# A change to a kernel

A Trainium2 kernel in raw Bass. Each change is traced through the code before it is run; then its result is given, and at the end why.

## The inputs

From the reference program:

~~~python
D_MODEL = 1024
BATCH = 1
SEQ = 256
DEPTH = 1
MOBA_HEADS = 8
MOBA_HEAD_DIM = 64
MOBA_WIDTH = MOBA_HEADS * MOBA_HEAD_DIM
MOBA_ROT_DIM = MOBA_HEAD_DIM // 4
MOBA_BLOCK = 256
MOBA_TOPK = 3
MOBA_Q_CHUNK = 128
MLA_HEADS = 8
MLA_NOPE = 64
MLA_ROPE = 32
MLA_V = 64
MLA_Q_LORA = 384
MLA_KV_LORA = 256
MLA_WIDTH = MLA_HEADS * MLA_V
MLA_Q_BLOCK = 128
ROPE_THETA = 500000.0
D_FF = 4 * D_MODEL
EPS = 1e-6
IN_WIDTH = 3 * MOBA_WIDTH + MLA_Q_LORA + MLA_KV_LORA + MLA_ROPE + 2 * D_MODEL
DEPTH_2 = 2
N_MIXERS = 2
HG_HEADS = 8
HG_DK = D_MODEL // HG_HEADS
HG_DV = D_MODEL // HG_HEADS
HG_KDIM = HG_HEADS * HG_DK
HG_VDIM = HG_HEADS * HG_DV
HG_CHUNK = 64
N_HGRN = (DEPTH_2 + 1) // 2
LRU_WIDTH = D_MODEL
LRU_BLOCKS = 4
LRU_BW = LRU_WIDTH // LRU_BLOCKS
CONV_WIDTH = 4
LRU_C = 8.0
N_LRU = DEPTH_2 // 2
D_FF_2 = ((8 * D_MODEL // 3 + 255) // 256) * 256
_drawn_inputs = setup_inputs
def setup_inputs(seed=0):
    out = dict(first_inputs(seed))
    for name, value in second_inputs(seed + 1).items():
        if name != "x":
            out[name + "_2"] = value
    return out
def setup_inputs(seed=0):
    import zlib
    import numpy as np
    out = dict(_drawn_inputs(seed))
    spreads = {}
    factors = {'b_gate': 8.0,
     'norm_mix_2': 3.044,
     'norm_ffn_2': 4.676,
     'norm_final_2': 8.176,
     'hgrn_lb_2': 8.0,
     'hgrn_norm_2': 7.107,
     'lru_conv_b_2': 14.922,
     'lru_ba_2': 64.0,
     'lru_bx_2': 64.0}
    for name, (base, spread) in spreads.items():
        noise = np.random.default_rng([zlib.crc32(name.encode()), seed]).standard_normal(out[name].shape)
        drawn = base * np.exp(spread * noise) if base else spread * noise
        out[name] = __import__('jax').numpy.asarray(drawn.astype(out[name].dtype))
    for name, factor in factors.items():
        out[name] = (out[name] * factor).astype(out[name].dtype)
    return out
~~~

## The kernel

This version passes the check below. Parts that the changes do not touch are left out, as marked.

~~~python
import numpy as np
import concourse.bass as bass
from concourse import mybir
from contextlib import ExitStack
F32 = mybir.dt.float32
F32R = mybir.dt.float32r
I32 = mybir.dt.int32
U8 = mybir.dt.uint8
ALU = mybir.AluOpType
ACT = mybir.ActivationFunctionType
AX = mybir.AxisListType.X
EPS = 1e-6
# ... lines 13 to 31 left out
    for col, width in ((1536, 384), (1920, 288), (0, 512), (512, 512)):
# ... lines 33 to 74 left out
def lay_chunk(w, key):
    if key[0] == "a":
        _, name, col, width, k, n = key
        return w[name][128 * k:128 * (k + n), col:col + width].reshape(n, 128, width).transpose(1, 0, 2)
    if key[0] == "s":
        _, pairs, kt = key
        return np.concatenate([w[name][:, 128 * f:128 * f + 128].reshape(kt, 128, 128).transpose(1, 0, 2)
                               for name, f in pairs], axis=1)
    if key[0] == "d":
        _, name, j = key
# ... lines 85 to 87 left out
def program(nc, x_d, pos_d, w_d, cols_d, rows_d, const_d, out_d):
    NRAW, NHL = 3, 4
    chunks = chunk_list()
# ... lines 91 to 96 stand in the diff
        return [at[("a", name, col, width, k, min(group, kt - k))] for k in range(0, kt, group)]
    def pair_at(name, a, b, kt=8):
        return at[("s", ((name, a), (name, b)), kt)]
    def d_at(name, j):
        return at[("d", name, j)]
    STAGES = ("pre_mlp", "mix0", "ffn0", "mix1", "ffn1")
    FLIP = numbered(*[("mix", t, g) for t in (0, 1) for g in (0, 1)],
                    *[(k, t, 0) for t in (0, 1) for k in ("cq", "ck")],
                    *[(k, t, 0) for t in (0, 1) for k in ("mq", "mk")],
                    *[("lq", t, g) for t in (0, 1) for g in (0, 1)],
                    *[(s, t, g) for s in ("merged", "pre_mlp", "mix0", "heads", "ffn0", "mix1", "ffn1")
# ... lines 108 to 118 stand in the diff
                    ("a", 0), ("b", 0), ("a", 1), ("b", 1), "w_out", "pre_mlp", "w_down", "mix0", ("hg", 1), ("hg", 2),
                    ("hg", 3), "hgrn_w_out", "ffn0", "ffn_out0", "mix1", "lru_w_out", "ffn1", "ffn_out1")
# ... lines 121 to 128 stand in the diff
    MLPS = (("relu", 16), ("glu0", 11), ("glu1", 11))
    HID = numbered(*[(s, j) for s, n in MLPS for j in range(n)])
    GLU = numbered(*[(s, j) for s, n in MLPS[1:] for j in range(n)])
# ... lines 132 to 135 left out
    with ctx:
        def sb(name, shape, dt=F32):
            return ctx.enter_context(nc.sbuf_tensor(name, shape, dt))
        def sem(name):
            return ctx.enter_context(nc.semaphore("s_" + name))
        raw = sb("raw", [128, NRAW, 2048])
        wH = sb("wH", [128, NHL, 2048], F32R)
        wL = sb("wL", [128, NHL, 2048], F32R)
        xr = sb("xr", [128, 2, 1024])
        xn = sb("xn", [128, 2, 1024])
# ... lines 146 to 148 left out
        bc = sb("bc", [128, 1024])
        ident = sb("ident", [128, 128])
        amask = sb("amask", [128, 384])
        hmask = sb("hmask", [128, 8, 128], U8)
# ... lines 153 to 167 stand in the diff
        scored, score_in, maxed, exped, scaled = (sem(n) for n in ("scored", "score_in", "maxed", "exped", "scaled"))
        p_flip, p_in, mixed, o_hi, o_lo = (sem(n) for n in ("p_flip", "p_in", "mixed", "o_hi", "o_lo"))
        gated, gate_done, branch_a, branch_b, merged_done = (
            sem(n) for n in ("gated", "gate_done", "branch_a", "branch_b", "merged"))
        relued, summed, hid_in, hid_hi, hid_lo, glu_sig, glu_mul = (
            sem(n) for n in ("relued", "summed", "hid_in", "hid_hi", "hid_lo", "glu_sig", "glu_mul"))
        bound_act, bound_dve = sem("bound_act"), sem("bound_dve")
# ... lines 175 to 179 left out
        y_gelu, conv, u_hi, u_lo, gate_sig, gate_x = (
            sem(n) for n in ("y_gelu", "conv", "u_hi", "u_lo", "gate_sig", "gate_x"))
        tanh_in, exp_in, root_in, fade, decay, scan_out, h_hi, h_lo = (
            sem(n) for n in ("tanh_in", "exp_in", "root_in", "fade", "decay", "scan_out", "h_hi", "h_lo"))
        act = (aH, aL)
        stat = [0]
        def stats(n):
# ... lines 187 to 193 stand in the diff
        lbt, ct = stats(40), stats(48)
        mx, e0, e1, lb, om = (lbt[:, 8 * i:8 * i + 8] for i in range(5))
        nl, z, w1, lw, c4, c8 = (ct[:, 8 * i:8 * i + 8] for i in range(6))
        posi = FF[:, 0:2].bitcast(I32)
# ... lines 198 to 203 stand in the diff
        va = FF[:, 0:1024].rearrange("p (t n) -> p t n", t=2)
        mqT = FF[:, 1024:2048].rearrange("p (k t) -> p k t", k=4)
        mkT = FF[:, 2048:3072].rearrange("p (k t) -> p k t", k=4)
        vb = FF[:, 3072:4096].rearrange("p (t n) -> p t n", t=2)
        gates = FF[:, 4096:8192].rearrange("p (t n) -> p t n", t=2)
# ... lines 209 to 224 left out
        bc2 = FF[:, 13824:14848]
        merged = xn
# ... lines 227 to 233 left out
        K = FF[:, 2048:4096].rearrange("p (h t) -> p h t", h=8)
        E0 = FF[:, 4096:6144]
        E1 = FF[:, 6144:7168]
        V = FF[:, 7168:9216].rearrange("p (t n) -> p t n", t=2)
        G = FF[:, 9216:11264].rearrange("p (t n) -> p t n", t=2)
        AC = FF[:, 11264:13312].rearrange("p (h t) -> p h t", h=8)
# ... lines 240 to 254 left out
        U_BANK, Y_BANK, G_BANK = (4, 5, 0, 1), (2, 3, 0, 6), (6, 4, 6, 4)
# ... lines 256 to 332 left out
        def _(e):
            own = [0]
            def mean_power(key, inv):
                n = 8 if key[0] == "heads" else 1
                out = power[key]
                ss = head_ss[key[1]] if key[0] == "heads" else sum_sq[key]
                own[0] += 1
                e.tensor_scalar(out, ss, inv, EPS, ALU.mult, ALU.add).then_inc(pool_own, 1)
# ... lines 341 to 361 stand in the diff
                n = 1024 // (2 * hs)
                for g in range(2):
# ... lines 364 to 374 left out
                        e.tensor_tensor(EE[lev % 2][g][:, 0:n], e2[:, :, 0], e2[:, :, 1], ALU.mult).then_inc(hg_k, 1)
            for t in range(2):
# ... lines 377 to 385 stand in the diff
            def lru_decay(n):
                e.wait_ge(fade, n + 1)
                e.tensor_scalar(RG[n], RG[n], -1.0, 1.0, ALU.mult, ALU.add).then_inc(decay, 1)
            for n in (0, 2):
                lru_gated(n)
                lru_gated(n + 1)
# ... lines 392 to 413 stand in the diff
                pv = ps[0:width, bank, 0:128 * n].rearrange("p (k t) -> p k t", t=128)
                e.activation(dst[0][:, 4 * g:4 * g + n, TOK[t]], pv, ACT.Copy).then_inc(flip_hi, 1)
            def copy(dst, bank, width):
                e.activation(dst, ps[:, bank, 0:width], ACT.Copy).then_inc(copied, 1)
# ... lines 418 to 429 stand in the diff
            e.wait_ge(half, HALF["cq"])
            copy(cq[:, 0, :], 0, 384)
            e.wait_ge(used, at["a", "w_in", 1536, 384, 4, 4] + 1)
# ... lines 433 to 435 left out
            e.activation(cs, ab, ACT.Sin, scale=-1.0, bias=consts[:, 1:2]).then_inc(roped, 1)
            split(6)
            e.wait_ge(half, HALF["ck"])
            copy(ckr[:, 0, :], 2, 288)
            e.wait_ge(used, at["a", "w_in", 1920, 288, 4, 4] + 1)
            copy(ckr[:, 1, :], 3, 288)
# ... lines 442 to 448 stand in the diff
            copy(qk[:, 0, 0:512], 0, 512)
            e.wait_ge(used, at["a", "w_in", 0, 512, 4, 4] + 1)
# ... lines 451 to 518 left out
            for t in range(2):
                e.wait_ge(gated, 7 + t)
                e.activation(gates[:, t, :], gates[:, t, :], ACT.Sigmoid).then_inc(gate_done, 1)
# ... lines 522 to 539 stand in the diff
                from_flip((name, 1, 0), act, 4, 4)
                from_flip((name, 1, 1), act, 5, 4)
                e.wait_ge(half, HALF[name])
                copy(to_tile(0), 6, 512)
                split(s1)
                e.wait_ge(used, chunk + 1)
                copy(to_tile(1), 7, 512)
# ... lines 547 to 657 left out
            def no_wait(t):
                return None
# ... lines 660 to 743 left out
            stage("ffn1", None, no_wait, "ffn_first1", a_at("ffn_first1", 0, 512, 8)[1], 133, 135,
                  lambda t: xn[:, t, 0:512])
# ... lines 746 to 753 stand in the diff
            def split(upto):
# ... lines 755 to 762 stand in the diff
                own[0] += 1
                instruction.then_inc(dve_own, 1)
            def settle():
                e.wait_ge(dve_own, own[0])
            def low_half(dst, src, high):
                return e.tensor_tensor(dst, src, high.bitcast(F32), ALU.subtract)
            def from_flip(key, dst, bank, n):
                _, t, g = key
                pv = ps[:, bank, 0:128 * n].rearrange("p (k t) -> p k t", t=128)
# ... lines 772 to 784 stand in the diff
            def rotate(v1, v2, heads, width, start, tmp, last):
                c, s = table(cs, heads, width, start), table(sn, heads, width, start)
                n = 2 * heads * width
# ... lines 788 to 793 left out
                settle()
                linked(e.tensor_tensor(v1, v1, b, ALU.subtract))
                e.tensor_tensor(v2, v2, a, ALU.add).then_inc(last, 1)
# ... lines 797 to 807 stand in the diff
            e.wait_ge(small_in, 80)
            linked(e.tensor_copy(hmask[:, :, :].rearrange("p l t -> p (l t)"), mtmp0))
            linked(e.tensor_copy(posf, posi))
# ... lines 811 to 818 left out
            src = ang
            for part in (PI_1, PI_2, PI_3):
                linked(e.scalar_tensor_tensor(rr, nn, -part, src, ALU.mult, ALU.add))
                settle()
                src = rr
# ... lines 824 to 831 left out
                e.scalar_tensor_tensor(s, s, power["lat", n], bc[:, g0:g0 + width], ALU.mult, ALU.mult
                                       ).then_inc(lat, 1)
# ... lines 834 to 904 left out
            def merge(n, t):
# ... lines 906 to 922 left out
                e.tensor_tensor(d, d, mtmp[:, t, :], ALU.add).then_inc(merged_done, 1)
# ... lines 924 to 926 left out
            merge(1, 0)
# ... lines 928 to 964 stand in the diff
                if piece == 0:
                    linked(e.tensor_tensor(mx, l0, l1, ALU.max))
                    settle()
                    e.tensor_tensor(e0, l0, mx, ALU.subtract).then_inc(bound_dve, 1)
                    e.tensor_tensor(e1, l1, mx, ALU.subtract).then_inc(bound_dve, 1)
# ... lines 970 to 1003 left out
            for j in range(16):
# ... lines 1005 to 1008 left out
                else:
# ... lines 1010 to 1014 left out
                    e.wait_ge(summed, SUMMED["relu", j])
                    e.scalar_tensor_tensor(q, pre[j % 2], 0.0, pre[j % 2], ALU.max, ALU.mult).then_inc(hid_in, 1)
                e.wait_ge(hid_in, j + 1)
                e.wait_ge(hid_hi, HID["relu", j])
                low_half(hid[j % 4][1], q, hid[j % 4][0]).then_inc(hid_lo, 1)
                if j == 2:
                    split(37)
# ... lines 1022 to 1028 stand in the diff
                c = slice(h, h + 1)
                e.wait_ge(hg_sig, 3 * h + 3)
# ... lines 1031 to 1033 left out
                e.tensor_scalar(E[:, h, :], E[:, h, :], om[:, c], lb[:, c], ALU.mult, ALU.add).then_inc(hg_in, 1)
# ... lines 1035 to 1110 left out
            def gated_mlp(layer):
# ... lines 1112 to 1116 left out
                for j in range(11):
# ... lines 1118 to 1134 left out
                    e.wait_ge(hid_hi, HID[name, j])
# ... lines 1136 to 1148 stand in the diff
            stage("mix1", None, out_done_wait("ffn_out0", 10), 117)
            def lru_conv(n):
                if n < 2:
                    e.wait_ge(turn, TURN["mix1", 1])
# ... lines 1153 to 1233 left out
            stage("ffn1", None, out_done_wait("lru_w_out", 3), 133)
            gated_mlp(1)
# ... lines 1236 to 1251 stand in the diff
                return e.matmul(out, lhs[0], rhs[0], start=False, stop=stop)
            def a_part(w, width, lhs, t, k, j0, j1, kt, bank):
                h, l = w
                for j in range(j0, j1):
                    c = slice(j * width, (j + 1) * width)
                    last = mm3(ps[:, bank, 0:width], (lhs[0][:, k + j, TOK[t]], lhs[1][:, k + j, TOK[t]]),
                               (h[:, c], l[:, c]), k + j == 0, k + j == kt - 1)
                return last
            def s_part(i, rhs, outs, kt=8):
                h, l = weights(i)
                for n, out in enumerate(outs):
                    for k in range(kt):
                        c = slice((kt * n + k) * 128, (kt * n + k + 1) * 128)
                        last = mm3(out, (h[:, c], l[:, c]), (rhs[0][:, k, :], rhs[1][:, k, :]), k == 0, k == kt - 1)
                last.then_inc(used, 1)
            def wide_part(i, banks):
                h, l = weights(i)
                for n, b in enumerate(banks):
# ... lines 1270 to 1273 left out
                    for k in range(8):
                        last = e.matmul(ps[:, b, 0:256], l[:, cs[k]], aH[:, k, :], start=False, stop=k == 7)
# ... lines 1276 to 1286 stand in the diff
                    last = e.transpose(ps[0:width, bank, 128 * j:128 * j + 128], src(j), ident[:, :])
                last.then_inc(flip, 1)
# ... lines 1289 to 1294 left out
            ck = a_at("w_in", 1536, 384, 8)
# ... lines 1296 to 1309 left out
            def a_tile(ck, width, lhs, kt, bank, free=None):
                for t in range(2):
                    if free is not None:
                        free(t)
                    for n, i in enumerate(ck):
                        w = held(i) if t else weights(i)
                        last = a_part(w, width, lhs, t, 4 * n, 0, min(4, kt - 4 * n), kt, bank + t)
# ... lines 1317 to 1451 left out
            def project(name, source, amid):
                flipped(source, 0)
                for j in range(3):
                    d_part(weights(d_at(name, j)), 0, act, 2 * j, j == 0, False)
# ... lines 1456 to 1462 stand in the diff
                        e.wait_ge(normed, NORM[name, t, g])
                        if t:
                            flipped(name, 0, g)
                        flips(xn_rows(t, g), 4, 4 + g)
# ... lines 1467 to 1475 stand in the diff
            def projected(name, source):
                def rest(beside):
                    flipped(source, 1)
                    for j in range(4):
                        if j == 3:
                            beside()
                        d_part(held(d_at(name, j)), 1, act, 2 * j, j == 0, j == 3).then_inc(used, 1)
                return rest
            def down_last(name, mlp, n):
                for j in range(n - 4, n):
# ... lines 1486 to 1488 left out
                    last = d_part(w, 0, hid[j % 4], 0, False, j == n - 1)
                last.then_inc(half, 1)
                def rest(beside):
# ... lines 1492 to 1496 left out
            def down(name, mlp, j):
                w = weights(d_at(name, j))
                e.wait_ge(hid_hi, HID[mlp, j])
                e.wait_ge(hid_lo, HID[mlp, j])
                d_part(w, 0, hid[j % 4], 0, j == 0, False)
                d_part(w, 1, hid[j % 4], 0, j == 0, False).then_inc(used, 1)
            def turned(name, outs):
                for t in range(2):
                    e.wait_ge(copied, COPY[name, t])
# ... lines 1506 to 1512 stand in the diff
                    if n == 3:
                        e.wait_ge(copied, COPY["pre_mlp", 1])
                    elif n > 3:
                        e.wait_ge(summed, SUMMED["relu", n - 2])
                    wide_part(pair_at("w_up", 2 * n, 2 * n + 1), (wide_bank(n), wide_bank(n) + 1))
                if j == 0:
# ... lines 1519 to 1529 stand in the diff
                elif h >= 4:
                    e.wait_ge(hg_sig, 3 * (h - 4) + 3)
                    e.wait_ge(hg_in, 3 * (h - 4) + 1)
                s_part(pair_at("hgrn_w_in", h, 8 + h), act, two(up_bank(h)))
            def level(g, lev):
# ... lines 1535 to 1545 left out
                for h in range(4):
                    for blk in range(2):
                        c = 256 * (h % 2) + 128 * blk
                        last = e.matmul(ps[:, b0 + h // 2, c:c + 128], K[:, 4 * g + h, TOK[blk]],
                                        Q[:, 4 * g + h, TOK[blk]], start=True, stop=True)
                last.then_inc(leveled, 1)
            def hg_piece(f):
                n, c, t = f // 4 + 1, f % 4 // 2, f % 2
                b = 2 if n % 2 else 0
# ... lines 1555 to 1561 stand in the diff
                if t:
                    last.then_inc(used, 1)
                elif c:
                    last.then_inc(half, 1)
# ... lines 1566 to 1570 left out
            def mix_v(t):
                for g in range(2):
# ... lines 1573 to 1580 left out
                    for h in range(4 * g, 4 * g + 4):
# ... lines 1582 to 1585 left out
                        last = e.matmul(o, AC[:, h, TOK[t]], V[:, t, c], start=not t, stop=True)
                    last.then_inc(head_out, 1)
            mix_v(0)
            for g in range(2):
# ... lines 1590 to 1592 left out
                for h in range(4):
                    last = e.matmul(ps[:, b0, 128 * h:128 * h + 128], K[:, 4 * g + h, 0:128],
# ... lines 1595 to 1604 left out
            def gated_mlp(layer, stage_name):
# ... lines 1606 to 1608 left out
                for j in range(1, 11):
                    for f in (2 * j, 2 * j + 1):
                        if f == 3:
                            e.wait_ge(copied, COPY[stage_name, 1])
                        elif f > 3:
                            e.wait_ge(summed, SUMMED[name, f - 2])
                        if f > 2:
# ... lines 1616 to 1622 stand in the diff
            rest = gated_mlp(0, "ffn0")
            stage("mix1", ("lru_w_in", 1024, 512, 8), rest)
            def lru_in(f, bank):
                s_part(pair_at("lru_w_in", f, f + 1), act, two(bank))
            def lru_gate(n):
# ... lines 1628 to 1638 left out
                for m in range(2):
                    for fo in range(2):
                        for k in range(2):
                            w0 = (2 * m + k) * 256 + 128 * fo
                            c = slice(w0, w0 + 128)
                            last = mm3(ps[:, G_BANK[n] + m, 256 * fo:256 * fo + 256], (h[:, c], l[:, c]),
                                       (u[0][:, k, :], u[1][:, k, :]), k == 0, k == 1)
                last.then_inc(used, 1)
            def lru_down(n, t):
                return d_part(held(d_at("lru_w_out", n)), t, hP[n % 3], 0, n == 0, n == 3)
            def lru_ready(n):
                weights(d_at("lru_w_out", n))
# ... lines 1651 to 1657 stand in the diff
            lru_in(14, U_BANK[3])
# ... lines 1659 to 1677 left out
            def rest(beside):
# ... lines 1679 to 1683 left out
            rest = gated_mlp(1, "ffn1")
# ... lines 1685 to 1741 left out
~~~

## The check

Each version is built for the chip and then run in the instruction-level simulator with its race detector on. The run must end, and the outputs must be finite and agree with the reference within bounds. A version can fail by a data race, a semaphore race, a deadlock, NaN or inf, wrong values, a read of memory that it has not written, or a refusal by the build. The simulator fills memory that was never written with NaN and refuses most reads of bytes that still belong to an earlier tile.

## Change 1, to the kernel above

~~~diff
--- before.py
+++ after.py
@@ -91,6 +91,10 @@
     offs = np.concatenate([[0], np.cumsum([128 * wd for _, wd in chunks])]).tolist()
     at = {key: i for i, (key, _) in enumerate(chunks)}
     TOK = (slice(0, 128), slice(128, 256))
+    SPARE = {at[("a", name, col, 512, k, 4)]: k // 4 for name, col in (("w_up", 0), ("hgrn_w_in", 2048)) for k in (0, 4)}
+    RING = [i for i in range(len(chunks)) if i not in SPARE]
+    ring_slot = {i: n % NHL for n, i in enumerate(RING)}
+    ring_before = {i: RING[n - NHL] for n, i in enumerate(RING) if n >= NHL}
     def numbered(*keys):
         return {key: n + 1 for n, key in enumerate(keys)}
     def a_at(name, col, width, kt, group=4):
@@ -108,11 +112,17 @@
                       for t in (0, 1) for g in (0, 1)])
     FLIP_LO = numbered(*[k for k in FLIP if k[0] not in ("mq", "mk", "lq")])
     NORM = numbered(*[(s, t, c) for s in ("mix",) + STAGES + ("final",) for t in (0, 1) for c in (0, 1)])
-    SQUARE = numbered(("mix", 0), ("mix", 1), *[("lat", n) for n in range(4)],
-                      *[(k, t) for t in (0, 1) for k in ("post_mix", "pre_mlp")],
-                      *[(k, t) for t in (0, 1) for k in ("post_mlp", "mix0")],
-                      *[(k, t) for k in ("ffn0", "mix1", "ffn1", "final") for t in (0, 1)])
-    keys = list(SQUARE)
+    def norm_order(*ends):
+        return [key for s, post in (("pre_mlp", "post_mix"), ("mix0", "post_mlp"), ("ffn0", None), ("mix1", None),
+                                    ("ffn1", None), ("final", None))
+                for t in (0, 1) for key in [(k, t) + end for k in ((post, s) if post else (s,)) for end in ends]]
+    LAT = [("lat", n) for n in range(4)]
+    SQUARE = numbered(("mix", 0), ("mix", 1), *LAT, *[key for key in norm_order((0,), (1,))
+                                                     if key[2] == 0 or key[0].startswith("post")])
+    FIRST = numbered(*[(s, t) for s in STAGES + ("final",) for t in (0, 1)])
+    MEAN = numbered(("mix", 0), ("mix", 1), *norm_order(()))
+    keys = list(MEAN)
+    keys[2:2] = LAT
     keys[keys.index(("ffn0", 0)):keys.index(("ffn0", 0))] = [("heads", 0), ("heads", 1)]
     POWER = numbered(*keys)
     HALF = numbered("cq", "ck", "q", "k", "vb", "lq0", "lq1", "va", *[("gate", n) for n in range(4)],
@@ -121,8 +131,8 @@
     COPY = numbered(*[(k, t) for k in ("cq", "ck", "q", "vb", "lq0", "lq1", "va", "pre_mlp", "mix0")
                       for t in (0, 1)], ("hg1", 0), ("hg1", 1),
                     *[(k, t) for k in ("ffn0", "mix1", "ffn1") for t in (0, 1)])
-    RESID = numbered(*[(s, t) for s in STAGES + ("final",) for t in (0, 1)])
-    POST = numbered(*[(s, t) for s in ("pre_mlp", "mix0") for t in (0, 1)])
+    RESID = numbered(*[(s, t, c) for s in STAGES + ("final",) for t in (0, 1) for c in (0, 1)])
+    POST = numbered(*[(s, t, c) for s in ("pre_mlp", "mix0") for t in (0, 1) for c in (0, 1)])
     TURN = numbered(*[(s, t) for s in ("pre_mlp", "ffn0", "mix1", "ffn1") for t in (0, 1)])
     BC = {k: 16 * n for k, n in numbered("pre_mix", "q_norm", "post_mix", "post_mlp", "h_norm", "final").items()}
     BG = {k: 16 * n for k, n in numbered("b_gate", "pre_mlp", "mix0", "ffn0", "mix1", "ffn1").items()}
@@ -153,15 +163,24 @@
         cols = sb("cols", [128, C_N])
         st = sb("st", [128, 256])
         consts = sb("consts", [128, 32])
+        ff_at = nc.sbuf_base
         FF = sb("FF", [128, 14848])
         ps = ctx.enter_context(nc.psum_tensor("ps", [128, 8, 512], F32))
+        spare_slots = [[nc.alloc_sbuf_tensor_at(f"spare{off}", [128, 2048], F32R, offset=ff_at + 4 * off)[:, :]
+                        for off in offs_hl] for offs_hl in ((4096, 9216), (11264, 0))]
+        def weight_slot(i):
+            if i in SPARE:
+                return spare_slots[SPARE[i]]
+            return wH[:, ring_slot[i], :], wL[:, ring_slot[i], :]
         raw_in = [sem(f"raw{n}") for n in range(NRAW)]
         x_in = [sem("x0"), sem("x1")]
         id_in, small_in, bc_in, bg_in, out_done = sem("id"), sem("in"), sem("bc"), sem("bg"), sem("out")
         hi, lo, used = sem("hi"), sem("lo"), sem("used")
         flip, half, turn = sem("flip"), sem("half"), sem("turn")
+        first_cols = sem("first_cols")
         flip_hi, flip_lo, copied, k_copied = sem("flip_hi"), sem("flip_lo"), sem("copied"), sem("k_copied")
-        squared, powered, normed, posted, resid = (sem(n) for n in ("squared", "powered", "normed", "posted", "resid"))
+        squared, meaned, powered, normed, posted, resid = (
+            sem(n) for n in ("squared", "meaned", "powered", "normed", "posted", "resid"))
         act_own, dve_own, pool_own = sem("act_own"), sem("dve_own"), sem("pool_own")
         angle, roped, lat, lat_k, q_turned = (sem(n) for n in ("angle", "roped", "lat", "lat_k", "q_turned"))
         kr_pe, kr_act = sem("kr_pe"), sem("kr_act")
@@ -187,7 +206,7 @@
             stat[0] += n
             assert stat[0] <= 256
             return st[:, stat[0] - n:stat[0]]
-        sum_sq = {key: stats(1) for key in SQUARE}
+        sum_sq = {key: stats(1) for key in [("mix", 0), ("mix", 1)] + LAT + norm_order((0,), (1,))}
         power = {key: stats(8 if key[0] == "heads" else 1) for key in POWER}
         head_ss = [stats(8) for _ in range(2)]
         head_m = [stats(6) for _ in range(3)]
@@ -198,6 +217,7 @@
         invf = FF[:, 16:40]
         mtmp0 = FF[:, 3072:4096]
         posf, ang, nn, rr, ab = (FF[:, 48:50], FF[:, 64:112], FF[:, 128:176], FF[:, 192:240], FF[:, 256:304])
+        square_out = FF[:, 6144:7168]
         rope = FF[:, 8256:8352]
         sn, cs = rope[:, 0:48], rope[:, 48:96]
         cq = FF[:, 8384:9152].rearrange("p (t n) -> p t n", t=2)
@@ -341,21 +361,21 @@
                 e.wait_ge(pool_own, own[0])
                 minus_half = consts[:, 0:1].to_broadcast([128, n]) if n > 1 else consts[:, 0:1]
                 e.tensor_tensor(out, out, minus_half, ALU.pow).then_inc(powered, 1)
-            def row_power(key, width):
-                e.wait_ge(squared, SQUARE[key])
-                mean_power(key, 1.0 / width)
-            e.wait_ge(dve_own, 2)
-            for t in range(2):
-                row_power(("mix", t), 1024)
+            def row_power(key):
+                e.wait_ge(meaned, MEAN[key])
+                e.tensor_tensor(power[key], power[key], consts[:, 0:1], ALU.pow).then_inc(powered, 1)
+            for t in range(2):
+                row_power(("mix", t))
             for n in range(4):
-                row_power(("lat", n), 384 if n < 2 else 256)
-            for t in range(2):
-                row_power(("post_mix", t), 1024)
-                row_power(("pre_mlp", t), 1024)
-            for t in range(2):
-                row_power(("post_mlp", t), 1024)
-                row_power(("mix0", t), 1024)
-            e.wait_ge(half, HALF["w_down"])
+                e.wait_ge(squared, SQUARE["lat", n])
+                mean_power(("lat", n), 1.0 / (384 if n < 2 else 256))
+            for t in range(2):
+                row_power(("post_mix", t))
+                row_power(("pre_mlp", t))
+            for t in range(2):
+                row_power(("post_mlp", t))
+                row_power(("mix0", t))
+            e.wait_ge(used, a_at("hgrn_w_in", 2048, 512, 8)[1] + 1)
             e.memset(AC, 0.0).then_inc(ac_zero, 1)
             for lev in range(1, 8):
                 hs = HS[lev]
@@ -377,9 +397,9 @@
                 e.wait_ge(head_sum, t + 1)
                 mean_power(("heads", t), 1.0 / 128)
             for t in range(2):
-                row_power(("ffn0", t), 1024)
-            for t in range(2):
-                row_power(("mix1", t), 1024)
+                row_power(("ffn0", t))
+            for t in range(2):
+                row_power(("mix1", t))
             def lru_gated(n):
                 e.wait_ge(gate_sig, 4 * n + 4)
                 e.tensor_tensor(IG[n], IG[n], UC[n], ALU.mult).then_inc(gate_x, 1)
@@ -392,22 +412,22 @@
                 lru_decay(n)
                 lru_decay(n + 1)
             for t in range(2):
-                row_power(("ffn1", t), 1024)
-            for t in range(2):
-                row_power(("final", t), 1024)
+                row_power(("ffn1", t))
+            for t in range(2):
+                row_power(("final", t))
         @block.scalar
         def _(e):
             done = [0]
             def split(upto):
                 for i in range(done[0], upto):
-                    if i >= NHL:
-                        e.wait_ge(used, i - NHL + 1)
+                    if i in ring_before:
+                        e.wait_ge(used, ring_before[i] + 1)
                     e.wait_ge(raw_in[i % NRAW], 16 * (i // NRAW + 1))
                     wd = chunks[i][1]
-                    e.activation(wH[:, i % NHL, 0:wd], raw[:, i % NRAW, 0:wd], ACT.Copy).then_inc(hi, 1)
+                    e.activation(weight_slot(i)[0][:, 0:wd], raw[:, i % NRAW, 0:wd], ACT.Copy).then_inc(hi, 1)
                 done[0] = upto
-            def square(key, out, src):
-                e.activation(out, src, ACT.Square, accum_out=sum_sq[key]).then_inc(squared, 1)
+            def square(key, out, src, scale=1.0 / 32.0):
+                e.activation(out, src, ACT.Square, scale=scale, accum_out=sum_sq[key]).then_inc(squared, 1)
             def from_flip(key, dst, bank, n, width=128):
                 _, t, g = key
                 e.wait_ge(flip, FLIP[key])
@@ -418,12 +438,12 @@
             e.wait_ge(dve_own, 2)
             e.activation(consts[:, 2:3], consts[:, 1:2], ACT.Square).then_inc(act_own, 1)
             e.wait_ge(x_in[0], 16)
-            square(("mix", 0), xn[:, 0, :], xr[:, 0, :])
+            square(("mix", 0), square_out, xr[:, 0, :])
             from_flip(("mix", 0, 0), act, 4, 4)
             from_flip(("mix", 0, 1), act, 5, 4)
             split(1)
             e.wait_ge(x_in[1], 16)
-            square(("mix", 1), xn[:, 1, :], xr[:, 1, :])
+            square(("mix", 1), square_out, xr[:, 1, :])
             split(4)
             from_flip(("mix", 1, 0), act, 6, 4)
             from_flip(("mix", 1, 1), act, 7, 4)
@@ -442,7 +462,7 @@
             for n, (src, width, g0, name) in enumerate(((cq, 384, 0, "cq"), (cq, 384, 0, "cq"),
                                                         (ckr, 256, 384, "ck"), (ckr, 256, 384, "ck"))):
                 e.wait_ge(copied, COPY[name, n % 2])
-                square(("lat", n), gates[:, n % 2, g0:g0 + width], src[:, n % 2, 0:width])
+                square(("lat", n), gates[:, n % 2, g0:g0 + width], src[:, n % 2, 0:width], 1.0)
             split(8)
             e.wait_ge(half, HALF["q"])
             e.wait_ge(flip_lo, FLIP_LO["mix", 1, 1])
@@ -522,18 +542,27 @@
             split(28)
             from_flip(("merged", 0, 0), act, 0, 4)
             from_flip(("merged", 0, 1), act, 1, 4)
-            split(30)
+            split(31)
             from_flip(("merged", 1, 0), act, 2, 4)
             from_flip(("merged", 1, 1), act, 3, 4)
             def stage_norm(name, post, t, y_done):
                 if post is not None:
-                    y_done(t)
-                    square((post, t), xn[:, t, :].rearrange("p (b n) -> p b n", b=2), ps[:, 2 * t:2 * t + 2, :])
-                e.wait_ge(resid, RESID[name, t])
-                square((name, t), xn[:, t, :], xr[:, t, :])
+                    for c in range(2):
+                        if c == 0:
+                            e.wait_ge(posted, POST[name, t, 0])
+                        else:
+                            y_done(t)
+                        square((post, t, c), square_out[:, 512 * c:512 * c + 512], ps[:, 2 * t + c, :])
+                e.wait_ge(resid, RESID[name, t, 0])
+                square((name, t, 0), square_out[:, 0:512], xr[:, t, 0:512])
             def stage(name, post, y_done, first, chunk, s0, s1, to_tile):
+                if post is not None:
+                    split(s0)
                 stage_norm(name, post, 0, y_done)
-                split(s0)
+                if post is None:
+                    split(s0)
+                else:
+                    split(s0 + 1)
                 from_flip((name, 0, 0), act, 4, 4)
                 from_flip((name, 0, 1), act, 5, 4)
                 stage_norm(name, post, 1, y_done)
@@ -746,8 +775,7 @@
             gated_mlp(1, "ffn1")
             split(164)
             for t in range(2):
-                e.wait_ge(resid, RESID["final", t])
-                square(("final", t), xn[:, t, :], xr[:, t, :])
+                stage_norm("final", None, t, no_wait)
         @block.vector
         def _(e):
             done, own = [0], [0]
@@ -755,8 +783,8 @@
                 for i in range(done[0], upto):
                     e.wait_ge(hi, i + 1)
                     wd = chunks[i][1]
-                    h = wH[:, i % NHL, 0:wd]
-                    e.tensor_tensor(wL[:, i % NHL, 0:wd], raw[:, i % NRAW, 0:wd], h.bitcast(F32), ALU.subtract
+                    h, l = weight_slot(i)
+                    e.tensor_tensor(l[:, 0:wd], raw[:, i % NRAW, 0:wd], h[:, 0:wd].bitcast(F32), ALU.subtract
                                     ).then_inc(lo, 1)
                 done[0] = upto
             def linked(instruction):
@@ -772,13 +800,31 @@
                 ks = slice(4 * g, 4 * g + n)
                 e.wait_ge(flip_hi, FLIP[key])
                 low_half(dst[1][:, ks, TOK[t]], pv, dst[0][:, ks, TOK[t]]).then_inc(flip_lo, 1)
-            def norm_rows(key, dst, src, gain):
-                _, t = key
-                e.wait_ge(powered, POWER[key])
-                for c in range(2):
-                    s = slice(512 * c, 512 * c + 512)
-                    e.scalar_tensor_tensor(dst[:, s], src[:, s], power[key], gain[:, s], ALU.mult, ALU.mult
-                                           ).then_inc(normed, 1)
+            def half_row(x, t, c):
+                return x[:, t, 512 * c:512 * c + 512]
+            def mean(key, t):
+                e.tensor_scalar(power[key, t], sum_sq[key, t, 0], sum_sq[key, t, 1], EPS, ALU.add, ALU.add
+                                ).then_inc(meaned, 1)
+            def norm_rows(name, t, gain):
+                if name == "mix":
+                    linked(e.tensor_tensor(half_row(xn, t, 0), half_row(xr, t, 0), gain[:, 0:512], ALU.mult))
+                    e.wait_ge(squared, SQUARE[name, t])
+                    e.tensor_scalar(power[name, t], sum_sq[name, t], EPS, None, ALU.add).then_inc(meaned, 1)
+                else:
+                    e.wait_ge(resid, RESID[name, t, 1])
+                    x = half_row(xr, t, 1)
+                    linked(e.scalar_tensor_tensor(square_out[:, 512:1024], x, 1.0 / 1024, x, ALU.mult, ALU.mult,
+                                                  accum_out=sum_sq[name, t, 1]))
+                    settle()
+                    e.wait_ge(squared, SQUARE[name, t, 0])
+                    mean(name, t)
+                    linked(e.tensor_tensor(half_row(xn, t, 0), half_row(xr, t, 0), gain[:, 0:512], ALU.mult))
+                settle()
+                e.wait_ge(powered, POWER[name, t])
+                e.tensor_scalar(half_row(xn, t, 0), half_row(xn, t, 0), power[name, t], None, ALU.mult
+                                ).then_inc(normed, 1)
+                e.scalar_tensor_tensor(half_row(xn, t, 1), half_row(xr, t, 1), power[name, t], gain[:, 512:1024],
+                                       ALU.mult, ALU.mult).then_inc(normed, 1)
             def table(x, heads, width, start):
                 v = x.rearrange("p (t f) -> p t f", t=2)[:, :, start:start + width]
                 return v.unsqueeze(2).to_broadcast([128, 2, heads, width])
@@ -797,11 +843,13 @@
             linked(e.memset(consts[:, 0:1], -0.5))
             linked(e.memset(consts[:, 1:2], float(np.pi / 2)))
             e.wait_ge(bc_in, BC["pre_mix"])
-            norm_rows(("mix", 0), xn[:, 0, :], xr[:, 0, :], bc[:, :])
+            e.wait_ge(x_in[0], 16)
+            norm_rows("mix", 0, bc)
             from_flip(("mix", 0, 0), act, 4, 4)
             from_flip(("mix", 0, 1), act, 5, 4)
             split(1)
-            norm_rows(("mix", 1), xn[:, 1, :], xr[:, 1, :], bc[:, :])
+            e.wait_ge(x_in[1], 16)
+            norm_rows("mix", 1, bc)
             split(4)
             from_flip(("mix", 1, 0), act, 6, 4)
             from_flip(("mix", 1, 1), act, 7, 4)
@@ -928,37 +976,56 @@
             from_flip(("merged", 0, 0), act, 0, 4)
             from_flip(("merged", 0, 1), act, 1, 4)
             merge(1, 1)
-            split(30)
+            split(31)
             from_flip(("merged", 1, 0), act, 2, 4)
             from_flip(("merged", 1, 1), act, 3, 4)
-            def stage_rows(name, post, t, y_done):
-                y = ps[:, 2 * t:2 * t + 2, :]
-                if post is None:
-                    v = xr[:, t, :].rearrange("p (b n) -> p b n", b=2)
-                    y_done(t)
-                    e.tensor_tensor(v, y, v, ALU.add).then_inc(resid, 1)
-                else:
-                    e.wait_ge(powered, POWER[post, t])
-                    if t == 0:
-                        e.wait_ge(bc_in, BC[post])
-                    e.scalar_tensor_tensor(xn[:, t, :].rearrange("p (b n) -> p b n", b=2), y, power[post, t],
-                                           bc[:, :].rearrange("p (b n) -> p b n", b=2), ALU.mult, ALU.mult
-                                           ).then_inc(posted, 1)
-                    e.wait_ge(posted, POST[name, t])
-                    e.tensor_tensor(xr[:, t, :], xr[:, t, :], xn[:, t, :], ALU.add).then_inc(resid, 1)
+            def stage_rows(name, t, y_done):
+                for c in range(2):
+                    if c == 0:
+                        e.wait_ge(first_cols, FIRST[name, t])
+                    else:
+                        y_done(t)
+                    e.tensor_tensor(half_row(xr, t, c), ps[:, 2 * t + c, :], half_row(xr, t, c), ALU.add
+                                    ).then_inc(resid, 1)
+            def stage_rows_post(name, post, t):
+                def with_gain(c):
+                    e.tensor_tensor(half_row(xn, t, c), ps[:, 2 * t + c, :], bc[:, 512 * c:512 * c + 512], ALU.mult
+                                    ).then_inc(posted, 1)
+                if t == 0:
+                    e.wait_ge(bc_in, BC[post])
+                e.wait_ge(first_cols, FIRST[name, t])
+                with_gain(0)
+                e.wait_ge(squared, SQUARE[post, t, 1])
+                mean(post, t)
+                with_gain(1)
+                e.wait_ge(powered, POWER[post, t])
+                for c in range(2):
+                    e.wait_ge(posted, POST[name, t, c])
+                    e.scalar_tensor_tensor(half_row(xr, t, c), half_row(xn, t, c), power[post, t],
+                                           half_row(xr, t, c), ALU.mult, ALU.add).then_inc(resid, 1)
             def stage(name, post, y_done, s0):
+                if post is not None:
+                    split(s0)
                 for t in range(2):
-                    stage_rows(name, post, t, y_done)
+                    if post is None:
+                        stage_rows(name, t, y_done)
+                    else:
+                        stage_rows_post(name, post, t)
                     if t == 0:
                         e.wait_ge(bg_in, BG[name])
-                    norm_rows((name, t), xn[:, t, :], xr[:, t, :], bc2)
-                    if t == 0:
+                    norm_rows(name, t, bc2)
+                    if t == 0 and post is None:
                         split(s0)
                     from_flip((name, t, 0), act, 4, 4)
                     from_flip((name, t, 1), act, 5, 4)
-            def no_wait(t):
-                return None
-            stage("pre_mlp", "post_mix", no_wait, 32)
+            def out_done_wait(name, j):
+                def wait(t):
+                    if t == 0:
+                        e.wait_ge(half, HALF[name])
+                    else:
+                        e.wait_ge(used, d_at(name, j) + 1)
+                return wait
+            stage("pre_mlp", "post_mix", None, 32)
             def lower_bounds(piece):
                 l0, l1 = cols[:, C_LB0:C_LB0 + 8], cols[:, C_LB1:C_LB1 + 8]
                 lam = cols[:, C_LAM:C_LAM + 8]
@@ -1022,7 +1089,8 @@
                 elif 4 <= j < 8:
                     lower_bounds(j - 4)
             split(62)
-            stage("mix0", "post_mlp", no_wait, 64)
+            e.wait_ge(hid_lo, HID["relu", 15])
+            stage("mix0", "post_mlp", None, 64)
             split(68)
             for h in range(8):
                 b = up_bank(h)
@@ -1136,13 +1204,6 @@
                     low_half(hid[j % 4][1], q, hid[j % 4][0]).then_inc(hid_lo, 1)
                     if j < 10:
                         split(glu_lead(layer, j + 1) + 4)
-            def out_done_wait(name, j):
-                def wait(t):
-                    if t == 0:
-                        e.wait_ge(half, HALF[name])
-                    else:
-                        e.wait_ge(used, d_at(name, j) + 1)
-                return wait
             stage("ffn0", None, out_done_wait("hgrn_w_out", 3), 84)
             gated_mlp(0)
             split(115)
@@ -1236,16 +1297,16 @@
             split(164)
             e.wait_ge(bc_in, BC["final"])
             for t in range(2):
-                stage_rows("final", None, t, out_done_wait("ffn_out1", 10))
-                norm_rows(("final", t), xn[:, t, :], xr[:, t, :], bc[:, :])
+                stage_rows("final", t, out_done_wait("ffn_out1", 10))
+                norm_rows("final", t, bc)
         @block.tensor
         def _(e):
             def weights(i):
                 e.wait_ge(hi, i + 1)
                 e.wait_ge(lo, i + 1)
-                return wH[:, i % NHL, :], wL[:, i % NHL, :]
+                return weight_slot(i)
             def held(i):
-                return wH[:, i % NHL, :], wL[:, i % NHL, :]
+                return weight_slot(i)
             def mm3(out, lhs, rhs, start, stop):
                 e.matmul(out, lhs[0], rhs[1], start=start, stop=False)
                 e.matmul(out, lhs[1], rhs[0], start=False, stop=False)
@@ -1276,11 +1337,12 @@
                 last.then_inc(used, 1)
             def d_part(w, t, lhs, f0, first, last):
                 h, l = w
-                for f in range(2):
-                    for c in range(2):
-                        s = slice(1024 * f + 512 * c, 1024 * f + 512 * c + 512)
-                        end = mm3(ps[:, 2 * t + c, :], (lhs[0][:, f0 + f, TOK[t]], lhs[1][:, f0 + f, TOK[t]]),
-                                  (h[:, s], l[:, s]), first and f == 0, last and f == 1)
+                for f, c in ((0, 0), (1, 0), (0, 1), (1, 1)) if last else ((0, 0), (0, 1), (1, 0), (1, 1)):
+                    s = slice(1024 * f + 512 * c, 1024 * f + 512 * c + 512)
+                    end = mm3(ps[:, 2 * t + c, :], (lhs[0][:, f0 + f, TOK[t]], lhs[1][:, f0 + f, TOK[t]]),
+                              (h[:, s], l[:, s]), first and f == 0, last and f == 1)
+                    if last and (f, c) == (1, 0):
+                        end.then_inc(first_cols, 1)
                 return end
             def flips(src, n, bank, width=128):
                 for j in range(n):
@@ -1456,7 +1518,7 @@
                 amid()
                 d_part(weights(d_at(name, 3)), 0, act, 6, False, True).then_inc(half, 1)
             project("w_out", "merged", lambda: flip_merged(1))
-            def stage(name, first, rest, first_width=512):
+            def stage(name, first, rest, late=2):
                 ck = a_at(*first)
                 def turn_rows(t):
                     for g in range(2):
@@ -1467,9 +1529,9 @@
                 rest(lambda: turn_rows(0))
                 flipped(name, 0)
                 a_part(weights(ck[0]), 512, act, 0, 0, 0, 4, 8, 6)
-                a_part(weights(ck[1]), 512, act, 0, 4, 0, 2, 8, 6)
+                a_part(weights(ck[1]), 512, act, 0, 4, 0, late, 8, 6)
                 turn_rows(1)
-                a_part(held(ck[1]), 512, act, 0, 4, 2, 4, 8, 6).then_inc(half, 1)
+                a_part(held(ck[1]), 512, act, 0, 4, late, 4, 8, 6).then_inc(half, 1)
                 flipped(name, 1)
                 a_part(held(ck[0]), 512, act, 1, 0, 0, 4, 8, 7).then_inc(used, 1)
                 a_part(held(ck[1]), 512, act, 1, 4, 0, 4, 8, 7).then_inc(used, 1)
@@ -1506,7 +1568,7 @@
                     for i, out in enumerate(outs):
                         last = e.transpose(out[:, TOK[t]], xn[:, t, 128 * i:128 * i + 128], ident[:, :])
                     last.then_inc(turn, 1)
-            stage("pre_mlp", ("w_up", 0, 512, 8), projected("w_out", "merged"))
+            stage("pre_mlp", ("w_up", 0, 512, 8), projected("w_out", "merged"), 3)
             for j in range(16):
                 n = j + 2
                 if n < 16:
@@ -1519,11 +1581,12 @@
                     turned("pre_mlp", two(0) + two(1))
                 if 0 < j < 13:
                     if j == 1:
-                        e.wait_ge(posted, POST["pre_mlp", 1])
+                        e.wait_ge(posted, POST["pre_mlp", 1, 1])
+                        e.wait_ge(squared, SQUARE["post_mix", 1, 1])
                         e.wait_ge(relued, 2)
                     down("w_down", "relu", j - 1)
             rest = down_last("w_down", "relu", 16)
-            stage("mix0", ("hgrn_w_in", 2048, 512, 8), rest)
+            stage("mix0", ("hgrn_w_in", 2048, 512, 8), rest, 3)
             for h in range(8):
                 if h in (2, 3):
                     e.wait_ge(copied, COPY["mix0", h - 2])
@@ -1555,7 +1618,8 @@
                 i = a_at("hgrn_w_in", 2048 + 512 * n, 512, 8)[c]
                 if c == 0:
                     if n < 3:
-                        e.wait_ge(posted, POST["mix0", 1])
+                        e.wait_ge(posted, POST["mix0", 1, 1])
+                        e.wait_ge(squared, SQUARE["post_mlp", 1, 1])
                     else:
                         e.wait_ge(copied, COPY["hg1", t])
                 last = a_part(held(i) if t else weights(i), 512, act, t, 4 * c, 0, 4, 8, b + t)
@@ -1616,7 +1680,7 @@
                             wide_part(pair_at(up, f, 22 + f), (wide_bank(f), wide_bank(f) + 1))
                     if j < 8:
                         if j == 1:
-                            e.wait_ge(resid, RESID[stage_name, 1])
+                            e.wait_ge(resid, RESID[stage_name, 1, 1])
                         down(f"ffn_out{layer}", name, j - 1)
                 return down_last(f"ffn_out{layer}", name, 11)
             stage("ffn0", ("ffn_first0", 0, 512, 8), projected("hgrn_w_out", "heads"))
@@ -1651,7 +1715,7 @@
                 e.wait_ge(h_hi, n + 1)
                 e.wait_ge(h_lo, n + 1)
             turned("mix1", two(4) + two(5))
-            e.wait_ge(resid, RESID["mix1", 1])
+            e.wait_ge(resid, RESID["mix1", 1, 1])
             lru_in(12, U_BANK[2])
             lru_gate(0)
             lru_gate(1)
~~~

### Trace

1. Hunks in order.
- Tables: SPARE, RING, ring_slot, ring_before; SQUARE, RESID and POST renumbered; FIRST and MEAN added.
- Buffers: `spare_slots` over FF columns 4096:6144, 9216:11264, 11264:13312, 0:2048; `square_out` at 6144:7168. Semaphores `first_cols` and `meaned`. `sum_sq` grows.
- Pool: `row_power` becomes a bare pow; `dve_own` wait removed; AC memset waits on `used`.
- Scalar: `split`, `square` scale, mix and lat squares, `stage_norm`, earlier splits, final.
- Vector: `split`, `mean`, `norm_rows`, `stage_rows`, `stage_rows_post`, `stage`, `hid_lo` wait.
- Tensor: `weight_slot`, `d_part` order, `late`, waits before banks 0..3 are rewritten.

2. Counts. `norm_order((0,), (1,))` gives, for each t of pre_mlp, (post_mix,t,0), (post_mix,t,1), (pre_mlp,t,0), (pre_mlp,t,1). The filter drops only (s,t,1) of keys whose name does not start with "post". Scalar issues post c=0, post c=1, then name c=0, so the numbers match. MEAN holds mix 0, mix 1, post_mix 0, pre_mlp 0, post_mix 1, and so on, the order in which vector calls `mean`. POWER inserts the four lat keys at index 2 and heads before ffn0, as Pool issues them.

3. Space in `st`: sum_sq 2+4+32 = 38, power 22+16 = 38, head_ss 16, head_m 18, lbt 40, ct 48. The sum is 198, within 256.

4. Does Pool read `consts[:, 0:1]` unordered now that `e.wait_ge(dve_own, 2)` is gone? Pool waits `meaned`; vector raises it after `squared`, and scalar squares after its own `dve_own` 2 wait. The chain covers the memset. Vector's third `linked` now may follow before scalar passes that wait, but it comes from the same vector queue, strict FIFO, behind both memsets, so 2 still means both memsets.

5. Arithmetic. Square with scale 1/32 sums x²/1024; vector's half uses 1.0/1024. `mean` adds both and EPS; Pool raises to -0.5. Lat keeps scale 1.0 and Pool's 1/width. mix adds EPS alone to a full-row sum. `mean` takes one [P,1] scalar and one immediate, both fp32. Values agree.

6. Same-engine reads after writes, which the Trainium skill's VectorE page says are not safe without a semaphore. The accumulator `sum_sq[name,t,1]` is `linked` and followed by `settle()` before `mean`. The gain product in xn is settled before the in-place `tensor_scalar`. In the post path `posted` POST[name,t,c] is awaited before xn is read, and RESID[name,t,1] before xr is squared; that count also covers half 0. Overwriting xn half 0 follows the same wait.

7. `square_out` collisions. Scalar writes 512:1024 in post c=1; vector writes it after `squared` SQUARE[post,t,1]. Scalar's next write there, t=1, comes after `posted` POST[name,1,0], which vector raises after settling its t=0 write. In plain stages scalar touches 0:512 only. mix 0 and mix 1 are separated by `from_flip(("mix",0,0))`, whose flip descends from the first squared. Later lat squares overlap 6144:6784, but scalar issues them after `from_flip(("mix", 1, 0))` too, whose flip descends from the second squared.

8. PSUM. `d_part` with last runs (0,0),(1,0),(0,1),(1,1), so `first_cols` fires when bank 2t is complete while the array moves to 2t+1. The TensorE page states matmuls complete in program order. Vector reads bank 2t after FIRST; scalar reads it after POST[name,t,0]; scalar reads bank 2t+1 after `y_done`; vector reads that after squared c=1. No two engines share a bank.
Accumulation: each bank's first flag stays at f=0 and its stop at f=1. Bank reordering leaves sums unchanged.

9. FIRST counts six stages times two. Last-flag calls: project and projected, down_last and rest, lru_down n=3 for each t, in t0, t1 order. Part of `down_last` is left out; the visible form has `j == n - 1`.

10. Bank reuse. `turned("pre_mlp", two(0) + two(1))` waits COPY pre_mlp; scalar's copies come after `from_flip((name,1,*))`, so after all reads of t=1. `down` at j=1 waits POST[...,1,1] and SQUARE["post_mix",1,1]. hg_piece has the same pair. The gated MLP waits RESID[...,1,1].

11. Weight ring. If w_up's first pair is chunks 30 and 31 (splits 30 and 32 suggest it) and hgrn's is 62 and 63, then chunk 32 has n=30 and waits for RING[26]=26, a w_out chunk. Its `used` rises in `rest` of t=1 before `beside()`, which needs normed t=0 only. Scalar reaches `split(s0 + 1)` after its t=0 squares and tensor needs nothing from it to get there: no cycle. Chunk 64 waits for chunk 58, also in `rest`. From chunk 68 on the predecessor is i-4 again.

12. Spare 0 hi sits on gates t=0. Scalar writes chunk 30 after `from_flip(("merged",0,1))`, which follows merge of t=0. Lo at 9216:11264 is written by vector after merge(1,1). Chunk 31 hi at 11264 and lo at 0:2048 (va) come later still; attention feeds merge. What else lives at 9216:13312 then is left out.

13. hgrn chunks. Scalar's `split(64)` runs before any wait on w_down's end, with no `used` guard for spares. If hid or the relu temporaries covered 4096:6144 or 11264:13312, tensor or vector could still be reading. Vector's lo gets the new `hid_lo` 15 wait. The hid placement is left out, so no fault can be shown.
- Afterwards: V at 7168:9216, the apparent target of the first 512 columns at 2048, misses every spare slot. G, E0 and AC follow: AC by `used` of the second hgrn chunk, G through later matmuls.

14. Build. `alloc_sbuf_tensor_at` overlays FF at `nc.sbuf_base` taken just before FF; names are distinct and byte offsets 4*off match fp32 columns. The Trainium skill does not say how the builder treats it. `late` = 3 splits j as 0..3 and 3..4, complete.

15. Forecast: the printed orderings all close and the version should pass. The riskiest new access is the unguarded spare write by scalar at mix0. For vector's share `e.wait_ge(hid_lo, HID["relu", 15])` closes it; scalar's rests on unseen placement, where a data race would be the first failure.

Verdict before the run: it passes the check (chance of passing: 75 in 100).

### Result

The version passed the check.

## Why change 1 passed

A near version failed with a data race:

~~~text
RaceCondition: Single-core race (core 0)
READ(xr) without proper synchronization with prior op WRITE(xr) that updates s_x1 to 16, but this READ only waited on s_x1 >= 0. The prior op is SDMA packets on HWDGE queue of SP (qSPDynamicHW) engines 0,1,2,3,4,5,6,7,8,9,10,11,12,13,14,15 (#4 on engine 0).
Prior Instruction I-60 :  SP DMACopy out=[dt.float32@xr_set+1024:[[2048, 128], [1, 1024]]] in=[dt.float32@x_in_set+131072:[[1024, 128], [1, 1024]]] queue=qSPDynamicHW mode=Copy oob_is_err=True cce_op=AluOpType.bypass single_packet=False ant_dge_precooked=True  update:S[s_x1]+=16
[cut]
~~~

From that version to this one (the hunks that bear on the fault; 10 others are left out):

~~~diff
--- before.py
+++ after.py
@@ -804,20 +804,26 @@
                 return x[:, t, 512 * c:512 * c + 512]
             def mean(key, t):
-                e.wait_ge(squared, SQUARE[key, t, 1])
                 e.tensor_scalar(power[key, t], sum_sq[key, t, 0], sum_sq[key, t, 1], EPS, ALU.add, ALU.add
                                 ).then_inc(meaned, 1)
             def norm_rows(name, t, gain):
-                linked(e.tensor_tensor(half_row(xn, t, 0), half_row(xr, t, 0), gain[:, 0:512], ALU.mult))
                 if name == "mix":
+                    linked(e.tensor_tensor(half_row(xn, t, 0), half_row(xr, t, 0), gain[:, 0:512], ALU.mult))
                     e.wait_ge(squared, SQUARE[name, t])
                     e.tensor_scalar(power[name, t], sum_sq[name, t], EPS, None, ALU.add).then_inc(meaned, 1)
                 else:
+                    e.wait_ge(resid, RESID[name, t, 1])
+                    x = half_row(xr, t, 1)
+                    linked(e.scalar_tensor_tensor(square_out[:, 512:1024], x, 1.0 / 1024, x, ALU.mult, ALU.mult,
+                                                  accum_out=sum_sq[name, t, 1]))
+                    settle()
+                    e.wait_ge(squared, SQUARE[name, t, 0])
                     mean(name, t)
-                linked(e.tensor_tensor(half_row(xn, t, 1), half_row(xr, t, 1), gain[:, 512:1024], ALU.mult))
+                    linked(e.tensor_tensor(half_row(xn, t, 0), half_row(xr, t, 0), gain[:, 0:512], ALU.mult))
                 settle()
                 e.wait_ge(powered, POWER[name, t])
-                for c in range(2):
-                    e.tensor_scalar(half_row(xn, t, c), half_row(xn, t, c), power[name, t], None, ALU.mult
-                                    ).then_inc(normed, 1)
+                e.tensor_scalar(half_row(xn, t, 0), half_row(xn, t, 0), power[name, t], None, ALU.mult
+                                ).then_inc(normed, 1)
+                e.scalar_tensor_tensor(half_row(xn, t, 1), half_row(xr, t, 1), power[name, t], gain[:, 512:1024],
+                                       ALU.mult, ALU.mult).then_inc(normed, 1)
             def table(x, heads, width, start):
                 v = x.rearrange("p (t f) -> p t f", t=2)[:, :, start:start + width]
@@ -838,8 +844,10 @@
             linked(e.memset(consts[:, 1:2], float(np.pi / 2)))
             e.wait_ge(bc_in, BC["pre_mix"])
+            e.wait_ge(x_in[0], 16)
             norm_rows("mix", 0, bc)
             from_flip(("mix", 0, 0), act, 4, 4)
             from_flip(("mix", 0, 1), act, 5, 4)
             split(1)
+            e.wait_ge(x_in[1], 16)
             norm_rows("mix", 1, bc)
             split(4)
~~~

The easiest place to break was the first read of `xr` on the vector queue. In the old kernel `norm_rows` began with `e.wait_ge(powered, POWER[key])`. That count came after scalar's square, which follows `e.wait_ge(x_in[t], 16)`, so vector inherited the DMA wait. The change moves a gain product ahead of that wait: in the "mix" branch, `half_row(xr, t, 0)` times `gain[:, 0:512]` is issued before `e.wait_ge(squared, SQUARE[name, t])`. The lines `e.wait_ge(x_in[0], 16)` and `e.wait_ge(x_in[1], 16)`, each just before its `norm_rows("mix", ...)` call, now order it.

The near version had the early product without those two waits. Its message names the DMA into `xr_set+1024`, the second row tile, and a read that "only waited on s_x1 >= 0". The reader is likely vector's product for t=1, since the cut message does not name it. The t=0 product also lacked an `x_in` wait there; the message says nothing of it.

The rule comes from the message and the Trainium skill's DMA page: data has landed only once the full 16 has arrived. The two waits supply that on the vector queue.

On a chip. No chip run of this version is shown, and a pass in the simulator leaves that open.

The trace in hindsight. The forecast was right, but no step examined the point where the near version broke: `x_in` appears in no step. Step 4 traced only the `consts` memset, and step 6 only same-engine hazards.

Step 12 is false in a detail: "lo at 0:2048 (va)". `va` is `FF[:, 0:1024]`; columns 1024:2048 are `mqT`. The other recounted numbers hold: 198 columns in `st`, chunk 32 waiting on 26, chunk 64 on 58.

Steps 9, 11, 12, 13 and 14 rested partly on left-out lines, a supposed chunk position or unknown builder behaviour. The pass settles step 14's doubt about the overlay allocation, which the build accepted, and, for the simulator only, step 13's about scalar's spare write.

To carry over. When a change moves a read of a DMA-loaded buffer ahead of a semaphore wait on the same engine, check whether that wait was what carried the DMA's completion. If so, look for a direct wait for the full 16, or another wait that carries it, before the moved read, for each tile.
